# A change to a kernel

A Trainium2 kernel in raw Bass. Each change is traced through the code before it is run; then its result is given, and at the end why.

## The inputs

From the reference program:

~~~python
D_MODEL = 1024
BATCH = 1
SEQ = 512
DEPTH = 1
DEC_BATCH = 8
DEC_SEQ = 1
PAST_LEN = 4096
PAGE_SIZE = 128
MIX = D_MODEL
RET_WIDTH = MIX // 2
RET_HEADS = 4
RET_DK = RET_WIDTH // RET_HEADS
RET_DV = RET_WIDTH // RET_HEADS
RET_CHUNK = 128
CONV_WIDTH = MIX - RET_WIDTH
CONV_K = 3
IN_COLS = 4 * RET_WIDTH + 3 * CONV_WIDTH
ROPE_BASE = 10000.0
PEER_HEADS = 8
PEER_NKEYS = 128
PEER_NEXPERTS = PEER_NKEYS * PEER_NKEYS
PEER_DKEY = 256
PEER_HALF = PEER_DKEY // 2
PEER_TOPK = 16
PEER_BLOCK = 128
N_MOD = 6
EPS = 1e-6
kernel_name = "hybrid_retention_shortconv_peer_step"
_drawn_inputs = setup_inputs
def setup_inputs(seed: int = 0) -> dict:
    key = jax.random.key(seed)
    ks = jax.random.split(key, 24)
    f32 = jnp.float32
    nrm = lambda k, shape, s: jax.random.normal(k, shape, f32) * s
    D = D_MODEL
    return {
        "x_prompt": nrm(ks[0], (BATCH, SEQ, D), 1.0),
        "x_sample": nrm(ks[1], (DEC_BATCH, DEC_SEQ, D), 1.0),
        "c_prompt": nrm(ks[2], (BATCH, D), 1.0),
        "c_sample": nrm(ks[3], (DEC_BATCH, D), 1.0),
        "state_ret": nrm(ks[4], (DEPTH, DEC_BATCH, RET_HEADS, RET_DK, RET_DV), 0.5),
        "cache_conv": nrm(ks[5], (DEPTH, DEC_BATCH, CONV_K - 1, CONV_WIDTH), 1.0),
        "w_ada": nrm(ks[6], (DEPTH, D, N_MOD * D), 0.5 * D ** -0.5),
        "b_ada": nrm(ks[7], (DEPTH, N_MOD * D), 0.01),
        "g_pre1": 1.0 + nrm(ks[8], (DEPTH, D), 0.05),
        "g_post1": 1.0 + nrm(ks[9], (DEPTH, D), 0.05),
        "g_pre2": 1.0 + nrm(ks[10], (DEPTH, D), 0.05),
        "g_post2": 1.0 + nrm(ks[11], (DEPTH, D), 0.05),
        "w_in": nrm(ks[12], (DEPTH, D, IN_COLS), D ** -0.5),
        "w_out": nrm(ks[13], (DEPTH, MIX, D), MIX ** -0.5),
        "conv_w": nrm(ks[14], (DEPTH, CONV_K, CONV_WIDTH), CONV_K ** -0.5),
        "conv_b": nrm(ks[15], (DEPTH, CONV_WIDTH), 0.01),
        "w_q": nrm(ks[16], (DEPTH, D, PEER_HEADS * PEER_DKEY), D ** -0.5),
        "sub_keys": nrm(ks[17], (DEPTH, PEER_HEADS, 2, PEER_NKEYS, PEER_HALF), PEER_HALF ** -0.5),
        "u_tab": nrm(ks[18], (DEPTH, PEER_NEXPERTS, D), D ** -0.5),
        "v_tab": nrm(ks[19], (DEPTH, PEER_NEXPERTS, D), PEER_HEADS ** -0.5),
    }
def setup_inputs(seed=0):
    import zlib
    import numpy as np
    out = dict(_drawn_inputs(seed))
    spreads = {}
    factors = {'g_post2': 3.875, 'conv_b': 3.468}
    for name, (base, spread) in spreads.items():
        noise = np.random.default_rng([zlib.crc32(name.encode()), seed]).standard_normal(out[name].shape)
        drawn = base * np.exp(spread * noise) if base else spread * noise
        out[name] = __import__('jax').numpy.asarray(drawn.astype(out[name].dtype))
    for name, factor in factors.items():
        out[name] = (out[name] * factor).astype(out[name].dtype)
    return out
~~~

## The kernel

This version passes the check below. Parts that the changes do not touch are left out, as marked.

~~~python
from contextlib import ExitStack
import numpy as np
import concourse.bass as bass
from concourse import mybir
F32 = mybir.dt.float32
F32R = mybir.dt.float32r
U32 = mybir.dt.uint32
ALU = mybir.AluOpType
ACT = mybir.ActivationFunctionType
AX = mybir.AxisListType
P = 128
D = 1024
KD = D // P
SEQ = 512
NS = 8
T = SEQ + NS
TH = T // 2
# ... lines 18 to 21 left out
EPS = 1e-6
# ... lines 23 to 25 left out
PH = 8
NK = 128
TOPK = 16
HK = PH * TOPK
TT = 112
TILES = -(-T // TT)
ND = (TILES - 1) * TT
TG = T - ND
# ... lines 34 to 52 left out
def build(nc, xT, cT, w_ada, b_ada, gains, w_in, w_out, w_q, keysT, utab, vtab, s0, conv_s, conv_w,
# ... lines 54 to 56 left out
    with outer:
        def sb(stack, name, shape, dt=F32, side="left"):
            return stack.enter_context(nc.sbuf_tensor(name, shape, dt, side=side))
        def sem(name):
            return outer.enter_context(nc.semaphore(name))
# ... lines 62 to 66 left out
        co = sb(outer, "co", [P, 4, KD, 1 + NS])
        tsm = sb(outer, "tsm", [P, KD, NS])
        rs = sb(outer, "rs", [P, T])
        ones, ident, iota = cst[:, 0, :], cst[:, 1, :], cst[:, 2, :]
        ps = outer.enter_context(nc.psum_tensor("ps", [P, 8, 512], F32))
        def pair(n):
            return ps[:, 2 * n:2 * n + 2, 0:TH]
        def halves(ap):
            return ap.rearrange("p (a b) -> p a b", a=2)
        def residual(note, await_step, m, slot, x_ok):
            rs_of_samples = rs[:, SEQ:T].unsqueeze(1).to_broadcast([P, KD, NS])
            await_step(note(nc.vector.tensor_tensor(tsm[:], m[:, :, SEQ:T], rs_of_samples, ALU.mult)))
            await_step(note(nc.vector.tensor_tensor(tsm[:], tsm[:], co[:, slot, :, 1:1 + NS], ALU.mult)))
            nc.vector.tensor_tensor(x[:, :, SEQ:T], x[:, :, SEQ:T], tsm[:], ALU.add)
            scaled = []
            for k in range(KD + 1):
                if k < KD:
                    scaled.append(note(nc.vector.tensor_tensor(m[:, k, 0:SEQ], m[:, k, 0:SEQ], rs[:, 0:SEQ],
                                                               ALU.mult)))
                if k:
                    await_step(scaled[k - 1])
                    nc.vector.scalar_tensor_tensor(
                        x[:, k - 1, 0:SEQ], m[:, k - 1, 0:SEQ], co[:, slot, k - 1, 0:1], x[:, k - 1, 0:SEQ],
                        ALU.mult, ALU.add).then_inc(x_ok, 1)
# ... lines 91 to 94 left out
        io = dict(xT=xT, cT=cT, b_ada=b_ada, gains=gains, keysT=keysT, utab=utab, vtab=vtab, s0=s0,
# ... lines 96 to 99 left out
        mixer_stage(nc, sem, sb, pair, halves, residual, on_chip, hh, hl, qp, io,
                    {ADA: w_ada, WIN: w_in, WOUT: w_out, WQ: w_q})
        io["ahead"] = ahead_dram
        peer_stage(nc, sem, sb, pair, halves, residual, on_chip, hh, hl, packed, qp, io)
def mixer_stage(nc, sem, sb, pair, halves, residual, on_chip, hh, hl, qp, io, w_dram):
    x, h, mod, cst, gain, co, tsm, rs, ps = on_chip
    ones, ident = cst[:, 0, :], cst[:, 1, :]
    stack = ExitStack()
    with stack:
# ... lines 109 to 128 left out
        both = sb(stack, "both", [2 * (1 + NS), 1 + NS])
# ... lines 130 to 229 left out
        with nc.Block() as block:
            @block.sync
            def _(sp):
                sp.dma_start(cs[:], io["cT"]).then_inc(in_c, 16)
                def load(n):
                    kind, at = order[n]
                    if n >= NSLOT:
                        last = n - NSLOT
                        if last in split:
                            sp.wait_ge(wl_ok, split.index(last) + 1)
                        else:
                            sp.wait_ge(mod_mm, rows_at[last] + 1)
                    sp.dma_start(wr[:, n % NSLOT], w_dram[kind][at]).then_inc(w_slot[n % NSLOT], 16)
                load(0)
                sp.dma_start(x[:], io["xT"]).then_inc(in_x, 16)
                sp.dma_start(cst[:], io["consts"]).then_inc(in_cst, 16)
                for n in range(1, NSLOT):
                    load(n)
                for dst, name in ((bad[:], "b_ada"), (gain[:], "gains"), (cw[:], "conv_w"),
                                  (exs[:, :, 0:CK - 1, :], "conv_s"), (kde[:], "kdecay")):
                    sp.dma_start(dst, io[name]).then_inc(in_misc, 16)
                for n in range(NSLOT, len(order)):
                    load(n)
                    c = n - OUT_AT
                    if c == 0:
                        sp.wait_ge(blank_ok, 1)
                    if 0 <= c < CLEARS:
# ... lines 257 to 259 left out
                        sp.dma_start(io["gates"][g:g + size, :, i * wide:(i + 1) * wide]
                                     .rearrange("g p c a t -> p g (c a t)"),
                                     blank[:].unsqueeze(1).to_broadcast([P, size, TT * GB // 2])).then_inc(io["cleared"], 16)
                    if n == ROWS_1 + 2:
                        sp.dma_start(tg[:], io["trig"]).then_inc(in_trig, 16)
                    if n == ROWS_1 + 6:
                        for hd in range(2):
                            sp.dma_start(dec[:, hd, :], io["decay"][hd]).then_inc(in_dec[hd], 16)
                        sp.dma_start(state, io["s0"]).then_inc(in_state, 16)
                    if n == ROWS_1 + 14:
                        sp.wait_ge(rot_mul, 2 * RH)
                        sp.dma_start(sel, io["starts"]).then_inc(in_sel, 16)
            @block.tensor
            def _(pe):
                done = [0]
# ... lines 275 to 467 left out
            def _(act):
# ... lines 469 to 478 left out
                def high(i):
# ... lines 480 to 483 left out
                    nc.scalar.activation(wh[:, i % 2], wr[:, n % NSLOT], ACT.Copy).then_inc(wh_ok, 1)
                def root(n):
                    act.wait_ge(ms_ok, n)
                    nc.scalar.activation(rs[:], rs[:], ACT.Sqrt).then_inc(rt_ok, 1)
                def high_h(n, shift):
                    base = (n - 1) * (1 + KD)
                    act.wait_ge(hk_ok, base + 1)
                    nc.scalar.activation(hh[:, :, SEQ:T], tsm[:], ACT.Copy).then_inc(hh_ok, 1)
# ... lines 492 to 498 left out
                nc.scalar.activation(cp[:, :, 0:1 + NS], cs[:], ACT.Copy).then_inc(chi_ok, 1)
                high(0)
                act.wait_ge(in_x, 16)
                nc.scalar.activation(mix[:], x[:], ACT.Square).then_inc(sq_ok, 1)
# ... lines 503 to 510 left out
                for i in range(N_IN):
                    if i + 1 < N_IN:
                        high(IN_AT + i + 1)
                    if i == V_AT + 1:
                        act.wait_ge(v_mm, 2)
                        nc.scalar.activation(vt[:], ps[:, 0:CHUNKS, :], ACT.Copy).then_inc(v_ok, 1)
                        nc.scalar.activation(vs[:], ps[:, CHUNKS, :], ACT.Copy).then_inc(v_ok, 1)
# ... lines 518 to 531 left out
                nc.scalar.activation(hh[:, RH:KD], mix[:, RH:KD], ACT.Copy).then_inc(hc_ok, 1)
                high(HEADS_AT + 1)
                act.wait_ge(in_misc, 16 * 5)
                for hd in range(RH):
# ... lines 536 to 538 left out
                    for c in range(CHUNKS):
                        nc.scalar.activation(kd[:, c, :], ps[:, 4, c * P:(c + 1) * P], ACT.Copy,
                                             scale=kde[:, hd, c:c + 1]).then_inc(kd_ok, 1)
# ... lines 542 to 545 left out
                    nc.scalar.activation(qk[:, 1, hd, 0:SEQ], ps[:, 5, :], ACT.Copy).then_inc(o_ok, 1)
                    act.wait_ge(st_mm, hd + 1)
                    nc.scalar.activation(so[:, hd, :], ps[:, 6, 0:P], ACT.Copy).then_inc(st_ok, 1)
# ... lines 549 to 553 left out
                nc.scalar.activation(qk[:, 1, :, SEQ:T], ps[:, 2, 0:RH * NS].rearrange("p (h b) -> p h b", h=RH),
                                     ACT.Copy).then_inc(o_ok, 1)
                def high_rows(hd):
                    act.wait_ge(ret_ok, hd + 1)
                    nc.scalar.activation(hh[:, hd], mix[:, hd], ACT.Copy).then_inc(hh_ok, 1)
                for hd in range(RH):
# ... lines 560 to 564 left out
                    nc.scalar.activation(t1, qk[:, 1, hd, :], ACT.Square).then_inc(oq_ok, 1)
                    act.wait_ge(ve_ok, hd + 1)
                    nc.scalar.activation(t2, t2, ACT.Sqrt).then_inc(sd_ok, 1)
# ... lines 568 to 573 left out
                for b in range(KD):
# ... lines 575 to 578 left out
                    nc.scalar.activation(halves(mix[:, b, :]), pair((M0 + b) % RING), ACT.Square).then_inc(m_ok, 1)
                root(2)
                copy_rows(2)
                for k in range(KD):
                    act.wait_ge(x1_ok, k + 1)
                    nc.scalar.activation(mix[:, k], x[:, k], ACT.Square).then_inc(sq_ok, 1)
# ... lines 585 to 590 left out
                for b in range(2 * PH):
# ... lines 592 to 594 left out
                    nc.scalar.activation(halves(qp[:, b, :]), pair((Q2 + b) % RING), ACT.Copy).then_inc(qp_ok, 1)
                act.wait_ge(qp_ok, 2 * PH)
            @block.gpsimd
            def _(pool):
                nc.gpsimd.memset(ext[:, :, 0:CK - 1], 0.0).then_inc(zero_ok, 1)
                nc.gpsimd.memset(blank[:], 0.0).then_inc(blank_ok, 1)
                for n in range(2 * RH):
                    pool.wait_ge(rot_mul, n + 1)
                    nc.gpsimd.tensor_tensor(qk[:, n // RH, n % RH, :], mix[:, n % 2, :], mix[:, 2 + n % 2, :],
                                            ALU.add).then_inc(rot_ok, 1)
# ... lines 605 to 610 left out
                pool.dma_start(io["conv_p"], ext[:, :, SEQ:SEQ + CK - 1]).then_inc(stored, 16)
                pool.dma_start(io["conv_so"], exs[:, :, 1:CK, :]).then_inc(stored, 16)
# ... lines 613 to 615 left out
                for hd in range(2, RH):
                    pool.wait_ge(pr_ok, CHUNKS * (hd - 1))
                    pool.dma_start(dec[:, hd % 2, :], io["decay"][hd]).then_inc(in_dec[hd], 16)
                pool.wait_ge(st_ok, RH)
                pool.dma_start(io["ret_p"], so[:]).then_inc(stored, 16)
                pool.wait_ge(sn_ok, NS)
                pool.dma_start(io["ret_s"], state).then_inc(stored, 16)
                pool.wait_ge(stored, 16 * 4)
            @block.vector
            def _(dve):
                done = [0]
# ... lines 627 to 630 left out
                def await_step(n):
                    dve.wait_ge(steps, n)
                def link(ins):
                    await_step(note(ins))
# ... lines 635 to 660 left out
                def modulated(n, slot, shift, first_high):
# ... lines 662 to 664 left out
                    nc.vector.tensor_tensor(tsm[:], tsm[:], mod[:, shift * KD:(shift + 1) * KD, 1:1 + NS],
                                            ALU.add).then_inc(hk_ok, 1)
                    for k in range(KD + 2):
                        if k < KD:
                            nc.vector.scalar_tensor_tensor(h[:, k, 0:SEQ], x[:, k, 0:SEQ], co[:, slot, k, 0:1],
                                                           rs[:, 0:SEQ], ALU.mult, ALU.mult).then_inc(hk_ok, 1)
# ... lines 671 to 674 left out
                        if k >= 2:
                            dve.wait_ge(hh_ok, first_high + k)
                            nc.vector.scalar_tensor_tensor(
                                hl[:, k - 2, 0:SEQ], h[:, k - 2, 0:SEQ], mod[:, shift * KD + k - 2, 0:1],
                                hh[:, k - 2, 0:SEQ].bitcast(F32), ALU.add, ALU.subtract).then_inc(hl_ok, 1)
# ... lines 680 to 683 left out
                nc.vector.tensor_tensor(both[:], ident[0:2 * (1 + NS), 0:1 + NS],
                                        ident[0:2 * (1 + NS), 1 + NS:2 * (1 + NS)], ALU.add).then_inc(both_ok, 1)
# ... lines 686 to 696 left out
                for i in range(N_IN):
# ... lines 698 to 713 left out
                    if V_AT + 6 <= i < V_AT + 8:
                        dve.wait_ge(zero_ok, 1)
                        for b in range(WB * (i - V_AT - 6), WB * (i - V_AT - 5)):
# ... lines 717 to 723 left out
                            nc.vector.tensor_tensor(exs[:, b, CK - 1, :], xv[:, 1, SEQ - TH:TH],
                                                    c[:, SEQ:T], ALU.mult).then_inc(u_ok, 1)
                    if i >= V_AT + 8:
                        dve.wait_ge(u_ok, RH)
                        for j in range(CK):
                            for b in range(WB * (i - V_AT - 8), WB * (i - V_AT - 7)):
                                y = mix[:, RH + b, :]
                                for tap, out in ((ext[:, b, j:j + SEQ], y[:, 0:SEQ]), (exs[:, b, j, :], y[:, SEQ:T])):
# ... lines 732 to 734 left out
                                    else:
                                        last = nc.vector.scalar_tensor_tensor(out, tap, cw[:, b, j:j + 1], out,
                                                                              ALU.mult, ALU.add)
                            link(last)
                        for b in range(WB * (i - V_AT - 8), WB * (i - V_AT - 7)):
                            y = halves(mix[:, RH + b, :])
                            dve.wait_ge(proj_mm, B0 + b + 1)
                            nc.vector.tensor_tensor(y, pair((B0 + b) % RING), y, ALU.mult).then_inc(conv_ok, 1)
                low(HEADS_AT)
                for hd in range(RH):
# ... lines 745 to 747 left out
                    for c in range(CHUNKS):
                        dve.wait_ge(sc_mm, CHUNKS * hd + c + 1)
                        nc.vector.tensor_tensor(pr[:, c, 0:SEQ - c * P], ps[:, c, 0:SEQ - c * P],
                                                dec[:, hd % 2, 0:SEQ - c * P], ALU.mult).then_inc(pr_ok, 1)
# ... lines 752 to 754 left out
                for b in range(NS):
                    dve.wait_ge(vb_mm, b + 1)
                    for hd in range(RH):
                        last = nc.vector.scalar_tensor_tensor(
                            state[:, b, hd, :], ps[:, b % 2, hd * P:(hd + 1) * P],
                            qk[:, 1, hd, SEQ + b:SEQ + b + 1], state[:, b, hd, :], ALU.mult, ALU.add)
# ... lines 761 to 765 left out
                for hd in range(RH):
                    o = qk[:, 1, hd, :]
                    dve.wait_ge(mu_mm, hd + 1)
                    nc.vector.scalar_tensor_tensor(halves(o), pair(0), -1.0 / P, halves(o), ALU.mult, ALU.add)\
# ... lines 770 to 773 left out
                    nc.vector.tensor_scalar(halves(t2), pair(1), 1.0 / P, EPS, ALU.mult, ALU.add)\
                        .then_inc(ve_ok, 1)
                    dve.wait_ge(sd_ok, hd + 1)
                    link(nc.vector.reciprocal(t2, t2))
# ... lines 778 to 784 left out
                for i in range(1, D // WC):
                    low(OUT_AT + i)
                inverse_rms(2)
                residual(note, await_step, scr, 1, x1_ok)
# ... lines 789 to 795 left out
def peer_stage(nc, sem, sb, pair, halves, residual, on_chip, hh, hl, packed, qp, io):
    x, h, mod, cst, gain, co, tsm, rs, ps = on_chip
    ones, ident, iota = cst[:, 0, :], cst[:, 1, :], cst[:, 2, :]
# ... lines 799 to 805 left out
    PARTS = GB
# ... lines 807 to 825 left out
        last = -(-(c + 1) * CH // OH)
        return next(m for m in range(NK) if batches(m) >= last) + 6
    def summed(n):
        return 0 if n < G0 else min(HK, -(-(n - G0 + 1) * HK // (NK - G0 - 1)))
    stack, early = ExitStack(), ExitStack()
    with stack:
# ... lines 832 to 834 left out
        a = sb(stack, "a", [P, NA, T])
# ... lines 836 to 838 left out
        gate = sb(stack, "gate", [TT, TILES, HK])
        where = sb(stack, "where", [TT, TILES, HK], U32)
        row = sb(stack, "row", [TT, HK], U32)
        token = sb(stack, "token", [P, 2])
        on_q = qp[:].rearrange("p j t -> p (j t)")
        vg = on_q[0:TG, 0:NG * D].rearrange("p (n d) -> p n d", n=NG)
        packed.close()
        pairs = sb(stack, "pairs", [P, NP, 2, D], F32, "right")
# ... lines 847 to 863 left out
        posf = sb(early, "posf", [TT, HK])
        start = sb(early, "start", [TT, HK])
        over = sb(early, "over", [TT, HK])
        ex = sb(early, "ex", [TT, PH, TOPK])
        den = sb(early, "den", [TT, PH])
        pick = sb(early, "pick", [TT, 2, HK])
        spread = sb(early, "spread", [TT, SPREAD, 2, HK])
        flat = over
        quarter = start[:].bitcast(U32)
        pt = sb(early, "pt", [P, SPREAD, 3, TT])
        ga, eq = (on_q[:, n * NE * OH * P:(n + 1) * NE * OH * P].rearrange("p (e t n) -> p e t n", e=NE, t=OH)
                  for n in range(2))
        stage = sb(early, "stage", [P, 2, NK, CH])
        early.close()
        aa = sb(stack, "aa", [P, NV, GB, ND])
        gt = sb(stack, "gt", [P, NV, NCH, GB, CH])
        ch = sb(stack, "ch", [P, NL, ND], F32R)
# ... lines 881 to 888 stand in the diff
        uh_ok = sem("uh_ok")
        ul_ok = sem("ul_ok")
        w_mm = sem("w_mm")
        a_ok = sem("a_ok")
        a_kept = [sem(f"a_kept{n}") for n in range(NA)]
        s_mm = sem("s_mm")
        s_ok = sem("s_ok")
# ... lines 896 to 905 left out
        g_ok = sem("gate_ok")
        kept = [sem(f"kept{c}") for c in range(2)]
        aa_in = [sem(f"aa_in{n}") for n in range(NV)]
        g_in = [sem(f"g_in{n}") for n in range(NV)]
        c_ok = sem("c_ok")
        ch_ok = sem("ch_ok")
        cl_ok = sem("cl_ok")
# ... lines 913 to 924 stand in the diff
        products = io["ahead"].rearrange("n p t -> (n p t)")
        rows_of_a = products.rearrange("(g p t) -> g p t", p=P, t=GB * T)
        with nc.Block() as block:
            @block.sync
            def _(sp):
                def load(m):
                    if m >= NW:
                        sp.wait_ge(ul_ok, m - NW + 1)
                    src = io["utab"][m].rearrange("p k e -> p (k e)") if m < NK else io["vtab"][:, m - NK, :]
                    sp.dma_start(us[:, m % NW], src).then_inc(w_in[m % NW], 16)
                def load_pair(j):
                    if j < FIRST_PAIR + NP:
                        sp.wait_ge(w_mm, NK)
                    else:
                        sp.wait_ge(ul_ok, NK + 2 * (j - NP + 1))
                    for part in range(PARTS):
                        n, at = divmod(part, PARTS // 2)
                        columns = slice(at * 2 * D // PARTS, (at + 1) * 2 * D // PARTS)
                        sp.dma_start(pairs[:, j % NP, n, columns], io["vtab"][:, 2 * j + n, columns])\
                            .then_inc(v_in[j % NP], 16)
                def keep(m):
                    to, at = rows_of_a[m // GB], m % GB
                    sp.wait_ge(a_ok, m + 1)
                    for low, high, base in ((0, ND, 0), (ND, T, GB * ND)):
                        width = high - low
                        sp.dma_start(to[:, base + at * width:base + (at + 1) * width], a[:, m % NA, low:high])\
                            .then_inc(a_kept[m % NA], 16)
                def store(c):
                    sp.wait_ge(g_ok, -(-(c + 1) * CH // OH))
                    sp.dma_start(io["gates"][:, :, SCATTERED * TT // CH + c].rearrange("g p a t -> p g (a t)"),
                                 stage[:, c % 2].rearrange("p (g a) t -> p g (a t)", a=GB)).then_inc(kept[c % 2], 16)
                def coefficients(q):
                    if q == 0:
                        for i in range(SCATTERED):
                            sp.wait_ge(scattered[i], 16 * HK)
                        for c in range(2):
                            sp.wait_ge(kept[c], 16 * (SPREAD * TT // CH // 2))
                    if q >= NV:
                        sp.wait_ge(cl_ok, (q - NV + 1) * GB)
                    for n in range(GB * q, GB * (q + 1)):
                        sp.wait_ge(*stored(n))
                    for at in range(PARTS):
                        sp.dma_start(aa[:, q % NV, at], rows_of_a[q][:, at * ND:(at + 1) * ND])\
                            .then_inc(aa_in[q % NV], 16)
                    for at in range(PARTS):
                        some = slice(at * NCH // PARTS, (at + 1) * NCH // PARTS)
                        sp.dma_start(gt[:, q % NV, some], io["gates"][q, :, some]).then_inc(g_in[q % NV], 16)
                load(0)
                sp.dma_start(keys[:], io["keysT"]).then_inc(in_keys, 16)
# ... lines 974 to 983 left out
                for m in range(NK + 2 * FIRST_PAIR - 6, NK):
                    keep(m)
                for j in range(FIRST_PAIR, FIRST_PAIR + NP):
                    load_pair(j)
                for n in range(NK):
                    q, j = (n + 2) // GB + NV - 1, n // 2 + NP
                    if n % GB == GB - 2 and NV <= q < NGRP:
# ... lines 991 to 1000 stand in the diff
                    tile = slice(i * TT, min(T, (i + 1) * TT))
                    rows = tile.stop - tile.start
                    for m in range(first, past):
                        if i or m >= 2:
                            pe.wait_ge(s_ok, i * 4 + m - 1)
                        for j in range(4 * m, 4 * m + 4):
                            last = nc.tensor.matmul(ps[0:rows, m % 2, (j % 4) * NK:(j % 4 + 1) * NK], qp[:, j, tile],
                                                    keys[:, j, :], start=True, stop=True)
                        last.then_inc(s_mm, 1)
                def turn():
                    pe.wait_ge(pick_ok, TILES - 1)
                    pe.wait_ge(s_ok, 4 * TILES)
                    for i in range(SPREAD):
                        for j in range(3):
                            src = gate[:, SCATTERED + i, :] if j == 2 else spread[:, i, j, :]
                            last = nc.tensor.transpose(ps[:, i, j * TT:(j + 1) * TT], src, ident[0:TT, 0:TT])
                        last.then_inc(pt_mm, 1)
                def matrices(b):
# ... lines 1019 to 1023 left out
                    for t in range(OH):
                        last = nc.tensor.matmul(ps[:, b % 2, t * P:(t + 1) * P], ga[:, b % NE, t, :],
# ... lines 1026 to 1029 left out
                for m in range(NK):
# ... lines 1031 to 1033 left out
                    out = pair(1 + m % 3)
                    for k in range(KD):
                        hi, lo = (w[:, m % NH, k * P:(k + 1) * P] for w in (uh, ul))
                        for q, (w, r) in enumerate(((hi, hl), (hi, hh), (lo, hh))):
                            for half in range(2):
                                last = nc.tensor.matmul(out[:, half, :], w, r[:, k, half * TH:(half + 1) * TH],
# ... lines 1040 to 1053 left out
                for n in range(NK):
                    m = NK + n
                    pe.wait_ge(ul_ok, m + 1)
                    pe.wait_ge(cl_ok, n + 1)
                    for k in range(KD):
                        hi, lo = (w[:, m % NH, k * P:(k + 1) * P] for w in (uh, ul))
                        for q, (w, r) in enumerate(((hi, cl), (hi, ch), (lo, ch))):
                            last = nc.tensor.matmul(ps[:, k, 0:ND], w, r[:, n % NL, :],
                                                    start=(n == 0 and q == 0), stop=(n == NK - 1 and q == 2))
                        if n == NK - 1:
# ... lines 1064 to 1084 stand in the diff
                    act.wait_ge(*landed(m))
                    if m >= NH:
                        act.wait_ge(w_mm, m - NH + 1)
                    nc.scalar.activation(uh[:, m % NH], raw(m), ACT.Copy).then_inc(uh_ok, 1)
                def gelu(m):
                    act.wait_ge(w_mm, m + 1)
                    if m >= NA:
                        act.wait_ge(*stored(m - NA))
                    nc.scalar.activation(halves(a[:, m % NA]), pair(1 + m % 3), ACT.Gelu_apprx_tanh).then_inc(a_ok, 1)
                def scores(i, first, past):
                    if i and first == 0:
                        act.wait_ge(pick_ok, i)
                    for m in range(first, past):
                        act.wait_ge(s_mm, i * 4 + m + 1)
                        rows = min(TT, T - i * TT)
                        nc.scalar.activation(s[0:rows, 4 * m:4 * m + 4, :], ps[0:rows, m % 2, :]
                                             .rearrange("p (j n) -> p j n", n=NK), ACT.Copy).then_inc(s_ok, 1)
# ... lines 1102 to 1104 left out
                def copied(b):
                    act.wait_ge(g_mm, b + 1)
                    at, gates = b * OH, ps[:, b % 2, :].rearrange("p (t n) -> p t n", t=OH)
                    while at < (b + 1) * OH:
# ... lines 1109 to 1112 left out
                        last = nc.scalar.activation(
                            stage[:, c % 2, :, at - c * CH:upto - c * CH].rearrange("p n t -> p t n"),
                            gates[:, at - b * OH:upto - b * OH, :], ACT.Copy)
                        at = upto
                    last.then_inc(g_ok, 1)
                def high_coefficients(n):
# ... lines 1119 to 1121 left out
                    nc.scalar.activation(ch[:, n % NL], aa[:, n // GB % NV, n % GB], ACT.Copy).then_inc(ch_ok, 1)
# ... lines 1123 to 1125 left out
                for m in range(LAST):
# ... lines 1127 to 1132 left out
                    if m == B0 - 1:
                        for i in range(SPREAD):
                            act.wait_ge(pt_mm, i + 1)
                            nc.scalar.activation(pt[:, i], ps[:, i, 0:3 * TT].rearrange("p (j t) -> p j t", j=3),
                                                 ACT.Copy).then_inc(pt_ok, 1)
                    for i in range(TILES):
                        if i and m == score_block(i):
                            scores(i, 0, 2)
                        if i and m == score_block(i) + 1:
                            scores(i, 2, 4)
                        if m == exp_block(i):
# ... lines 1144 to 1161 stand in the diff
                words = products.unsqueeze(1)
                values = io["vtab"].rearrange("a b d -> (a b) d")
                pool.wait_ge(io["cleared"], 16 * CLEARS)
                for i, hd in [(0, hd) for hd in range(4)] + [(1 - n % 2, n // 2 + 4 * (n % 2)) for n in range(PH)]\
                        + [(1, hd) for hd in range(4, PH)]:
                    pool.wait_ge(pick_ok, i + 1)
                    if hd:
                        pool.wait_ge(scattered[i], 16 * TOPK * hd)
                    for r in range(hd * TOPK, (hd + 1) * TOPK):
                        nc.gpsimd.indirect_dma_start(
                            out=gates, out_offset=bass.IndirectOffsetOnAxis(ap=where[:, i, r:r + 1], axis=0),
                            in_=gate[:, i, r:r + 1], in_offset=None, compute_op=ALU.add).then_inc(scattered[i], 16)
# ... lines 1174 to 1177 left out
                for r in range(-GCH, HK):
                    if r + GCH < HK:
                        at = r + GCH
                        nc.gpsimd.indirect_dma_start(
                            out=ag[:, at:at + 1], out_offset=None, in_=words,
                            in_offset=bass.IndirectOffsetOnAxis(ap=where[0:TG, TILES - 1, at:at + 1], axis=0))\
                            .then_inc(ag_in[at // GCH], 16)
                    if r >= 0:
                        if r >= NG:
                            pool.wait_ge(fg_ok, r - NG + 1)
                        nc.gpsimd.indirect_dma_start(
# ... lines 1189 to 1194 stand in the diff
                lows = [0]
                calls = [0]
                sums = [0]
                def step(ins):
                    done[0] += 1
                    ins.then_inc(steps, 1)
                    return done[0]
                def await_step(n):
                    dve.wait_ge(steps, n)
                def settle():
                    dve.wait_ge(steps, done[0])
# ... lines 1206 to 1230 left out
                def choose(i):
                    sets = range(2 * PH)
                    calls[0] = 0
                    for j in sets:
# ... lines 1235 to 1238 left out
                        if j == 2 * PH - 1:
                            step(last)
                        between()
                    settle()
                    for j in sets:
                        last = nc.vector.match_replace(s2[:, j, :], top[:, j, 0:8], s[:, j, :], LOWEST)
                        if j == 2 * PH - 1:
                            step(last)
# ... lines 1247 to 1251 left out
                    for j in sets:
                        last = nc.vector.max(top[:, j, 8:16], s2[:, j, :])
                        if j == 2 * PH - 1:
                            step(last)
# ... lines 1256 to 1259 left out
                    while r < TOPK:
                        n = ROW.count(ROW[r])
                        w = ROW[r]
                        last = nc.vector.tensor_tensor(
                            cand[:, :, AT[r]:AT[r] + n * w].rearrange("p h (a b) -> p h a b", b=w),
                            both[:, 0, :, r:r + n].unsqueeze(3).to_broadcast([TT, PH, n, w]),
                            both[:, 1, :, 0:w].unsqueeze(2).to_broadcast([TT, PH, n, w]), ALU.add)
                        r += n
                    step(last)
# ... lines 1269 to 1271 left out
                    step(last)
# ... lines 1273 to 1276 left out
                    step(last)
                    step(nc.vector.tensor_copy(topf[:], topi[:]))
# ... lines 1279 to 1282 left out
                    step(last)
# ... lines 1284 to 1290 left out
                    step(last)
# ... lines 1292 to 1299 left out
                    step(last)
                    nc.vector.tensor_tensor(ex[:], best[:], best[:, :, 0:1].to_broadcast([TT, PH, TOPK]),
                                            ALU.subtract).then_inc(best_ok, 1)
                    settle()
                    step(nc.vector.tensor_copy(posf[:], pos[:].rearrange("p h k -> p (h k)")))
# ... lines 1305 to 1309 left out
                    nc.vector.tensor_scalar(over[:], posf[:], -float(AT[8]), 0.0, ALU.add, ALU.max)
                    step(nc.vector.tensor_tensor(work, posf[:].unsqueeze(2).to_broadcast([TT, HK, TOPK]),
                                                 starts.unsqueeze(1).to_broadcast([TT, HK, TOPK]), ALU.is_ge))
                    settle()
                    wide = work2[:, :, 0:8]
                    step(nc.vector.tensor_tensor(wide, work[:, :, 1:9],
                                                 widths.unsqueeze(1).to_broadcast([TT, HK, 8]), ALU.mult))
                    settle()
                    step(nc.vector.tensor_tensor(by_head(work), by_head(work),
                                                 diff[:].unsqueeze(2).to_broadcast(shape), ALU.mult))
                    step(nc.vector.tensor_reduce(start[:], wide, AX.X, ALU.add))
                    between(8)
                    await_step(done[0] - 1)
                    step(nc.vector.tensor_reduce(pick[:, 0, :], work, AX.X, ALU.add))
                    await_step(done[0] - 1)
                    step(nc.vector.tensor_tensor(start[:], start[:], over[:], ALU.add))
                    settle()
                    step(nc.vector.tensor_tensor(posf[:], posf[:], start[:], ALU.subtract))
                    settle()
                    step(nc.vector.tensor_tensor(work, posf[:].unsqueeze(2).to_broadcast([TT, HK, TOPK]),
                                                 iota[0:TT, 0:TOPK].unsqueeze(1).to_broadcast([TT, HK, TOPK]),
                                                 ALU.is_equal))
                    dve.wait_ge(ex_ok, i + 1)
                    step(nc.vector.tensor_reduce(den[:], ex[:], AX.X, ALU.add))
                    settle()
                    step(nc.vector.tensor_tensor(by_head(work), by_head(work),
                                                 keys_at[:, 1].unsqueeze(2).to_broadcast(shape), ALU.mult))
                    step(nc.vector.reciprocal(den[:], den[:]))
                    between(8)
                    settle()
                    nc.vector.tensor_tensor(gate[:, i, :].rearrange("p (h k) -> p h k", h=PH), ex[:],
                                            den[:].unsqueeze(2).to_broadcast([TT, PH, TOPK]), ALU.mult)
                    step(nc.vector.tensor_reduce(pick[:, 1, :], work, AX.X, ALU.add))
# ... lines 1343 to 1346 left out
                    step(nc.vector.tensor_scalar(quarter, pick[:, 1, :], 1.0 / GB, 0.625, ALU.mult, ALU.add))
                    if i == TILES - 1:
                        step(nc.vector.scalar_tensor_tensor(row[:], pick[:, 0, :], float(NK), pick[:, 1, :],
                                                            ALU.mult, ALU.add))
                    settle()
                    step(nc.vector.scalar_tensor_tensor(flat[:], quarter, float(P), pick[:, 0, :],
                                                        ALU.mult, ALU.add))
                    step(nc.vector.scalar_tensor_tensor(pick[:, 1, :], quarter, -float(GB), pick[:, 1, :],
                                                        ALU.mult, ALU.add))
                    settle()
                    wide, tall, base = (T, TG, GB * ND) if i == TILES - 1 else (ND, CH, i * TT * GB)
                    step(nc.vector.tensor_scalar(flat[:], flat[:], float(GB * wide),
                                                float(base + GB * tall - P * GB * wide), ALU.mult, ALU.add))
                    settle()
                    step(nc.vector.scalar_tensor_tensor(flat[:], pick[:, 1, :], float(tall), flat[:],
                                                        ALU.mult, ALU.add))
                    settle()
                    at = token[0:TT, 0:1] if i == TILES - 1 else token[0:TT, 1:2]
                    nc.vector.tensor_scalar(where[:, i, :], flat[:], at, None, ALU.add).then_inc(pick_ok, 1)
# ... lines 1366 to 1375 left out
                def gathered():
                    r = sums[0]
                    sums[0] += 1
                    if r % GCH == 0:
                        part = slice(r, r + GCH)
                        dve.wait_ge(ag_in[r // GCH], 16 * GCH)
                        step(nc.vector.tensor_tensor(ag[:, part], ag[:, part], gate[0:TG, TILES - 1, part], ALU.mult))
                        await_step(done[0])
                    dve.wait_ge(vg_in[r % NG], 16 * (r // NG + 1))
                    if r:
                        dve.wait_ge(fg_ok, r)
                    nc.vector.scalar_tensor_tensor(fg[:], vg[:, r % NG, :], ag[:, r:r + 1], fg[:],
                                                   ALU.mult, ALU.add).then_inc(fg_ok, 1)
                step(nc.vector.tensor_tensor(rs[:, 0:P], ident, iota, ALU.mult))
                await_step(done[0])
                step(nc.vector.tensor_reduce(token[:, 0:1], rs[:, 0:P], AX.X, ALU.add))
                await_step(done[0])
                step(nc.vector.tensor_scalar(token[:, 1:2], token[:, 0:1], float(CH), None, ALU.is_ge))
                for c in range(2, TT // CH):
                    await_step(done[0])
                    step(nc.vector.scalar_tensor_tensor(token[:, 1:2], token[:, 0:1], float(c * CH), token[:, 1:2],
                                                        ALU.is_ge, ALU.add))
                await_step(done[0])
                step(nc.vector.scalar_tensor_tensor(token[:, 1:2], token[:, 1:2], float((GB - 1) * CH), token[:, 0:1],
                                                    ALU.mult, ALU.add))
# ... lines 1401 to 1406 left out
                for m in range(lows[0], LAST):
                    n = m - NK
                    if n == -LEAD:
                        dve.wait_ge(kept[0], 16 * (SPREAD * TT // CH // 2))
                        dve.wait_ge(kept[1], 16 * (SPREAD * TT // CH // 2))
                        nc.vector.memset(fg[:], 0.0)
                    if 0 <= n + LEAD < NK:
                        coefficients(n + LEAD)
                    low()
                    if 0 <= n + 1 < NK:
# ... lines 1417 to 1434 stand in the diff
    f32 = np.float32
    a = {k: np.asarray(v) for k, v in inputs.items()}
    laid = {}
    def rows_to_partitions(m):
        return np.ascontiguousarray(m.reshape(-1, P, m.shape[-1]).transpose(1, 0, 2))
    def columns(w):
        return np.ascontiguousarray(w.reshape(KD, P, -1, WC).transpose(2, 1, 0, 3))
    tokens = np.concatenate([a["x_prompt"][0], a["x_sample"][:, 0]])
    laid["xT"] = rows_to_partitions(tokens.T)
    laid["cT"] = rows_to_partitions(np.concatenate([a["c_prompt"], a["c_sample"]]).T)
    laid["w_ada"] = columns(a["w_ada"][0])
    laid["b_ada"] = np.ascontiguousarray(a["b_ada"][0].reshape(-1, P).T)
    laid["gains"] = np.ascontiguousarray(
        np.stack([a[n][0].reshape(KD, P) for n in ("g_pre1", "g_post1", "g_pre2", "g_post2")]).transpose(2, 0, 1))
    laid["w_in"] = columns(a["w_in"][0])
    laid["w_out"] = columns(a["w_out"][0])
    laid["w_q"] = columns(a["w_q"][0])
    laid["keysT"] = np.ascontiguousarray(a["sub_keys"][0].reshape(2 * PH, NK, P).transpose(2, 0, 1))
    laid["utab"] = np.ascontiguousarray(a["u_tab"][0].reshape(NK, NK, KD, P).transpose(1, 3, 2, 0))
    laid["vtab"] = np.ascontiguousarray(a["v_tab"][0].reshape(NK, NK, D))
# ... lines 1455 to 1458 left out
    half = P // 2
    freqs = (f32(10000.0) ** (-np.arange(half, dtype=f32) / half)).astype(f32)
    where = np.concatenate([np.arange(SEQ), np.full(NS, PAST)]).astype(f32)
# ... lines 1462 to 1467 left out
    rel = np.arange(SEQ)[None, :] - np.arange(P)[:, None]
    laid["decay"] = np.where(rel >= 0, gamma[:, None, None] ** np.maximum(rel, 0), 0.0).astype(f32)
    age = SEQ - 1 - np.arange(SEQ).reshape(CHUNKS, P)
# ... lines 1471 to 1475 left out
    laid["consts"] = np.ascontiguousarray(np.stack(
        [np.ones((P, P)), np.eye(P), np.tile(np.arange(P), (P, 1)), rows]).transpose(1, 0, 2).astype(f32))
# ... lines 1478 to 1480 left out
    outs = {"yT": (P, KD, T), "ret_p": (P, RH, P), "conv_p": (P, RH, CK - 1), "ret_s": (P, NS, RH, P),
# ... lines 1482 to 1484 left out
    args["ahead_dram"] = nc.dram_tensor("ahead_dram", (AHEAD, P, T), F32, kind="Internal").ap()
    build(nc, **args)
    r = run_bass_kernel_spmd(nc, [laid], core_ids=[0]).results[0]
    y = r["yT"].transpose(2, 1, 0).reshape(T, D)
    return (y[None, :SEQ], y[SEQ:, None, :],
# ... lines 1490 to 1493 left out
~~~

## The check

Each version is built for the chip and then run in the instruction-level simulator with its race detector on. The run must end, and the outputs must be finite and agree with the reference within bounds. A version can fail by a data race, a semaphore race, a deadlock, NaN or inf, wrong values, a read of memory that it has not written, or a refusal by the build. The simulator fills memory that was never written with NaN and refuses most reads of bytes that still belong to an earlier tile. The race detector takes semaphore waits and drains, with what follows from them, as order. Queue order serves between TensorE's matmuls and transposes, except in the row-tile case below; on another engine it does not order a compute instruction's write after an earlier compute instruction's read, whatever the distance. It also counts as data races, when nothing orders them, two engines on one PSUM bank and 32-partition quadrant, reads included; two matmuls from different row tiles of one tiling mode into one bank and quadrant; and two Pool instructions in which different Q7 cores both read or both write the same 16 partitions, the cores being counted from each operand's start partition. A wait on an engine's compute instruction covers its earlier compute instructions. Most reads of SBUF or PSUM bytes last written under another tensor's name are refused, padding included.

## Change 1, to the kernel above

~~~diff
--- before.py
+++ after.py
@@ -881,8 +881,13 @@
         cl = sb(stack, "cl", [P, NL, ND], F32R)
         fg = sb(stack, "fg", [TG, D])
         ag = sb(stack, "ag", [TG, HK])
+        gr = sb(stack, "gr", [TG, 1])
+        dr = sb(stack, "dr", [TT, ND // TT])
         acc = h
         squares = qp[:, 0:KD, :]
+        gathered_squares = on_q[0:TG, KD * T:KD * T + D]
+        TP = SEQ - ND
+        ON_POOL = (0, 2, 4)
         in_keys = sem("in_keys")
         w_in = [sem(f"w_in{n}") for n in range(NW)]
         v_in = [sem(f"v_in{n}") for n in range(NP)]
@@ -913,12 +918,20 @@
         ag_in = [sem(f"ag_in{n}") for n in range(HK // GCH)]
         vg_in = [sem(f"vg_in{n}") for n in range(NG)]
         fg_ok = sem("fg_ok")
+        gms_ok = sem("gms_ok")
+        grt_ok = sem("grt_ok")
+        fn_ok = sem("fn_ok")
         f_mm = sem("f_mm")
         f_ok = sem("f_ok")
         fsq_ok = sem("fsq_ok")
+        sum_ok = sem("sum_ok")
         ft_mm = sem("ft_mm")
-        fss_mm, fms_ok, frt_ok = (sem(n) for n in ("fss_mm", "fms_ok", "frt_ok"))
+        fss_mm, fms_ok, frt_ok, fr_ok = (sem(n) for n in ("fss_mm", "fms_ok", "frt_ok", "fr_ok"))
+        fb_mm = sem("fb_mm")
+        frs_ok = sem("frs_ok")
+        t_ok = sem("t_ok")
         y_ok = sem("y_ok")
+        yp_ok = sem("yp_ok")
         y_out = sem("y_out")
         def stored(n):
             return a_kept[n % NA], 32 * (n // NA + 1)
@@ -991,10 +1004,13 @@
                         coefficients(q)
                     if n % 2 and FIRST_PAIR + NP <= j < NK // 2:
                         load_pair(j)
-                for k in range(0, KD, 2):
-                    sp.wait_ge(y_ok, k + 2)
-                    sp.dma_start(io["yT"][:, k:k + 2], x[:, k:k + 2]).then_inc(y_out, 16)
-                sp.wait_ge(y_out, 16 * KD // 2)
+                for k in range(KD):
+                    if k in ON_POOL:
+                        sp.wait_ge(yp_ok, ON_POOL.index(k) + 1)
+                    else:
+                        sp.wait_ge(y_ok, k + 1 - len([n for n in ON_POOL if n < k]))
+                    sp.dma_start(io["yT"][:, k], x[:, k]).then_inc(y_out, 16)
+                sp.wait_ge(y_out, 16 * KD)
             @block.tensor
             def _(pe):
                 def scores(i, first, past):
@@ -1064,21 +1080,25 @@
                             last.then_inc(f_mm, 1)
                     if n < NK - 1:
                         last.then_inc(w_mm, 1)
-                pe.wait_ge(fg_ok, HK)
+                pe.wait_ge(fn_ok, 1)
+                pe.wait_ge(f_ok, 2)
+                pe.wait_ge(fsq_ok, 2)
                 for k in range(KD):
-                    pe.wait_ge(f_ok, k // 4 + 1)
-                    pe.wait_ge(fsq_ok, k // 4 + 1)
-                    last = nc.tensor.transpose(ps[:, k // 4, k % 4 * TG:(k % 4 + 1) * TG], fg[:, k * P:(k + 1) * P],
-                                               ident[0:TG, 0:TG])
-                    if k % 4 == 3:
-                        last.then_inc(ft_mm, 1)
-                pe.wait_ge(f_ok, 4)
-                pe.wait_ge(fsq_ok, KD + 2)
-                for k in range(KD):
-                    for half in range(2):
-                        last = nc.tensor.matmul(pair(1)[:, half, :], ones, squares[:, k, half * TH:(half + 1) * TH],
-                                                start=(k == 0), stop=(k == KD - 1))
+                    columns = fg[:, k * P:(k + 1) * P]
+                    nc.tensor.transpose(ps[:, 0, k * TP:(k + 1) * TP], columns[0:TP], ident[0:TP, 0:TP])
+                    last = nc.tensor.transpose(ps[:, 1, ND + k * NS:ND + (k + 1) * NS], columns[TP:TG],
+                                               ident[TP:TG, TP:TG])
+                last.then_inc(ft_mm, 1)
+                pe.wait_ge(sum_ok, 1)
+                for c in range(ND // TT):
+                    last = nc.tensor.matmul(ps[0:TT, 1, c:c + 1], squares[:, 0, c * TT:(c + 1) * TT], ones[:, 0:1],
+                                            start=True, stop=True)
                 last.then_inc(fss_mm, 1)
+                pe.wait_ge(fr_ok, 1)
+                for c in range(ND // TT):
+                    last = nc.tensor.matmul(ps[:, 1, c * TT:(c + 1) * TT], dr[:, c:c + 1].to_broadcast([TT, P]),
+                                            ident[0:TT, 0:TT], start=True, stop=True)
+                last.then_inc(fb_mm, 1)
             @block.scalar
             def _(act):
                 def high(m):
@@ -1144,18 +1164,16 @@
                             exponential(i)
                     if 0 <= m + LEAD - NK + 1 < NK:
                         high_coefficients(m + LEAD - NK + 1)
-                act.wait_ge(fg_ok, HK)
+                act.wait_ge(gms_ok, 1)
+                nc.scalar.activation(gr[:], gr[:], ACT.Sqrt).then_inc(grt_ok, 1)
                 for k in range(KD):
                     act.wait_ge(f_mm, k + 1)
                     nc.scalar.activation(squares[:, k, 0:ND], ps[:, k, 0:ND], ACT.Square).then_inc(fsq_ok, 1)
-                for q in range(2):
-                    act.wait_ge(ft_mm, q + 1)
-                    nc.scalar.activation(squares[:, 4 * q:4 * q + 4, ND:T],
-                                         ps[:, q, 0:4 * TG].rearrange("p (k t) -> p k t", k=4), ACT.Square)\
-                        .then_inc(fsq_ok, 1)
                 act.wait_ge(fms_ok, 1)
-                nc.scalar.activation(rs[:], rs[:], ACT.Sqrt).then_inc(frt_ok, 1)
-                act.wait_ge(frt_ok, 1)
+                nc.scalar.activation(dr[:], dr[:], ACT.Sqrt).then_inc(frt_ok, 1)
+                act.wait_ge(fb_mm, 1)
+                nc.scalar.activation(rs[:, 0:ND], ps[:, 1, 0:ND], ACT.Copy).then_inc(frs_ok, 1)
+                act.wait_ge(frs_ok, 1)
             @block.gpsimd
             def _(pool):
                 gates = io["gates"].rearrange("g p c a t -> (g p c a t)").unsqueeze(1)
@@ -1189,6 +1207,10 @@
                             out=vg[:, r % NG, :], out_offset=None, in_=values,
                             in_offset=bass.IndirectOffsetOnAxis(ap=row[0:TG, r:r + 1], axis=0))\
                             .then_inc(vg_in[r % NG], 16)
+                for n, k in enumerate(ON_POOL):
+                    pool.wait_ge(t_ok, k + 1)
+                    nc.gpsimd.tensor_tensor(x[:, k, 0:ND], x[:, k, 0:ND], acc[:, k, 0:ND], ALU.add).then_inc(yp_ok, 1)
+                pool.wait_ge(yp_ok, len(ON_POOL))
             @block.vector
             def _(dve):
                 done = [0]
@@ -1417,18 +1439,57 @@
                         low_coefficients(n + 1)
                     while n >= 0 and sums[0] < summed(n):
                         gathered()
+                dve.wait_ge(fg_ok, HK)
+                step(nc.vector.tensor_tensor(gathered_squares, fg[:], fg[:], ALU.mult))
+                await_step(done[0])
+                step(nc.vector.tensor_reduce(gr[:], gathered_squares, AX.X, ALU.add))
+                await_step(done[0])
+                nc.vector.tensor_scalar(gr[:], gr[:], 1.0 / D, EPS, ALU.mult, ALU.add).then_inc(gms_ok, 1)
+                dve.wait_ge(grt_ok, 1)
+                step(nc.vector.reciprocal(gr[:], gr[:]))
+                await_step(done[0])
+                nc.vector.tensor_scalar(fg[:], fg[:], gr[:], None, ALU.mult).then_inc(fn_ok, 1)
+                for k in range(2):
+                    dve.wait_ge(f_mm, k + 1)
+                    nc.vector.tensor_copy(acc[:, k, 0:ND], ps[:, k, 0:ND]).then_inc(f_ok, 1)
+                for k in range(1, KD):
+                    dve.wait_ge(fsq_ok, k + 1)
+                    last = nc.vector.tensor_tensor(squares[:, 0, 0:ND], squares[:, 0, 0:ND], squares[:, k, 0:ND],
+                                                   ALU.add)
+                    if k < KD - 1:
+                        await_step(step(last))
+                last.then_inc(sum_ok, 1)
+                dve.wait_ge(ft_mm, 1)
+                step(nc.vector.tensor_tensor(
+                    acc[:, :, ND:SEQ], ps[:, 0, :].rearrange("p (k t) -> p k t", k=KD),
+                    co[:, 3, :, 0:1].to_broadcast([P, KD, TP]), ALU.mult))
+                step(nc.vector.tensor_tensor(tsm[:], ps[:, 1, ND:SEQ].rearrange("p (k t) -> p k t", k=KD),
+                                             co[:, 3, :, 1:1 + NS], ALU.mult))
+                dve.wait_ge(fss_mm, 1)
+                nc.vector.tensor_scalar(dr[:], ps[0:TT, 1, 0:ND // TT], 1.0 / D, EPS, ALU.mult, ALU.add)\
+                    .then_inc(fms_ok, 1)
+                await_step(done[0])
+                nc.vector.tensor_tensor(x[:, :, ND:SEQ], x[:, :, ND:SEQ], acc[:, :, ND:SEQ], ALU.add)
+                dve.wait_ge(frt_ok, 1)
+                nc.vector.reciprocal(dr[:], dr[:]).then_inc(fr_ok, 1)
+                nc.vector.tensor_tensor(x[:, :, SEQ:T], x[:, :, SEQ:T], tsm[:], ALU.add)
+                dve.wait_ge(fb_mm, 1)
+                def scaled(k):
+                    m, scale = (acc[:, k, 0:ND], ps[:, 1, 0:ND]) if k < 2 else (ps[:, k, 0:ND], rs[:, 0:ND])
+                    if k == 2:
+                        dve.wait_ge(frs_ok, 1)
+                    nc.vector.scalar_tensor_tensor(acc[:, k, 0:ND], m, co[:, 3, k, 0:1], scale,
+                                                   ALU.mult, ALU.mult).then_inc(t_ok, 1)
+                def added(k):
+                    if k in ON_POOL:
+                        return
+                    dve.wait_ge(t_ok, k + 1)
+                    nc.vector.tensor_tensor(x[:, k, 0:ND], x[:, k, 0:ND], acc[:, k, 0:ND], ALU.add).then_inc(y_ok, 1)
                 for k in range(KD):
-                    dve.wait_ge(fsq_ok, k + 1)
-                    nc.vector.tensor_copy(acc[:, k, 0:ND], ps[:, k, 0:ND]).then_inc(f_ok, 1)
-                for q in range(2):
-                    dve.wait_ge(fsq_ok, KD + q + 1)
-                    nc.vector.tensor_copy(acc[:, 4 * q:4 * q + 4, ND:T],
-                                          ps[:, q, 0:4 * TG].rearrange("p (k t) -> p k t", k=4)).then_inc(f_ok, 1)
-                dve.wait_ge(fss_mm, 1)
-                nc.vector.tensor_scalar(halves(rs[:]), pair(1), 1.0 / D, EPS, ALU.mult, ALU.add).then_inc(fms_ok, 1)
-                dve.wait_ge(frt_ok, 1)
-                await_step(step(nc.vector.reciprocal(rs[:], rs[:])))
-                residual(step, await_step, acc, 3, y_ok)
+                    scaled(k)
+                    if k:
+                        added(k - 1)
+                added(KD - 1)
 def kernel(**inputs):
     from concourse import bacc
     from concourse.bass_utils import run_bass_kernel_spmd
~~~

### Trace

1. Hunks in order.
- 881: adds `gr` [TG,1], `dr` [TT,4], view `gathered_squares` of `qp`, `TP`, `ON_POOL`.
- 913: adds semaphores.
- 991 (SP): one store per k, waiting on `yp_ok` or `y_ok`.
- 1064 (PE): transposes into banks 0 and 1, column-sum matmuls and broadcast matmuls in bank 1.
- 1144 (ACT): drops the `fg_ok` wait, adds Sqrt of `gr` and `dr`, copies bank 1 to `rs`.
- 1189 (Pool): adds `acc` into `x` for k = 0, 2, 4.
- 1417 (DVE): new tail; `residual` is gone; the bank copies now wait on `f_mm`.

2. Constants. T = 520, TT = 112, TILES = 5, ND = 448, TG = 72, TP = 64, ND // TT = 4. Bank 0 transposes fill 8·64 = 512 columns. Bank 1 transposes fill 448 to 512. `gathered_squares` spans columns 4160 to 5184 of `on_q`; `qp` has 16·520 = 8320 columns, so it is in bounds and lies beyond `squares` (0 to 4160). It may overlap `vg`, but `dve.wait_ge(fg_ok, HK)` puts the write after every `vg` read. The two new SBUF tensors hold 20 bytes a partition.

3. Operand legality. `columns[TP:TG]` and `ident[TP:TG, TP:TG]` both start at partition 64 with 8 rows, a legal tile row. Pool touches only SBUF. Each new DVE op has at most one PSUM tensor: in `scaled`, k < 2 takes `ps[:, 1]` as scale with `acc` in SBUF; k ≥ 2 takes `ps[:, k]` with `rs`. `dr[:, c:c + 1].to_broadcast([TT, P])` is a zero-step stationary operand; the Trainium skill does not say whether it is refused.

4. The DVE copies of banks 0 and 1. Before: `dve.wait_ge(fsq_ok, k + 1)` put the copy after ACT's square of the same bank. Now:
- DVE: `dve.wait_ge(f_mm, k + 1)`, then `tensor_copy(acc[:, k, 0:ND], ps[:, k, 0:ND])`.
- ACT: `act.wait_ge(f_mm, k + 1)`, then `activation(squares[:, k, 0:ND], ps[:, k, 0:ND], ACT.Square)`.

Does anything order the two readers? ACT's chain: Sqrt of `gr` (`grt_ok`), then square k = 0 at `f_mm` ≥ 1. DVE's chain: `grt_ok` ≥ 1, reciprocal, `fn_ok`, then copy k = 0 at `f_mm` ≥ 1. DVE knows only that ACT finished the Sqrt, which precedes the squares. ACT knows only `gms_ok`, which precedes the copies. The first `fsq_ok` wait on DVE stands after both copies. `f_mm` comes from PE and releases both engines at once. So ACT and DVE read bank 0, all 128 partitions, with no order, and bank 1 likewise at `f_mm` = 2. The Trainium skill, PSUM — Partial Sum Buffer, states that two engines on one bank and quadrant collide, a ScalarE read against a VectorE read included. The check counts the same pair as a data race. This is a fault on every schedule.

5. Can the run reach that point, or does it deadlock first? `gms_ok` needs `fg_ok` = HK. `summed(127)` = min(128, ceil((128 − G0)·128/(127 − G0))) = 128, so DVE has issued all sums inside its loop. ACT waits on `gms_ok` after its main loop, where it waited on `fg_ok` before; nothing DVE needs from ACT before `gms_ok` lies behind that wait. `f_mm` depends on the main loop only. Both readers are reached.

6. The `gr` chain. Square, reduce and scale are linked by `await_step`. The Sqrt waits on `gms_ok`, the reciprocal on `grt_ok`. The in-place scaling of `fg` follows `await_step`, which covers the earlier read of `fg`. PE reads `fg` after `fn_ok`. Closed by those waits.

7. The transposes overwrite banks 0 and 1. `f_ok` ≥ 2 and `fsq_ok` ≥ 2 cover both readers of both banks. The two transposes per k come from different rows (0 and 64) but go to different banks. Within a bank all come from one row tile.

8. The sum of squares. k = 1 waits `fsq_ok` ≥ 2, k = 7 waits 8; the trips are chained by `await_step(step(last))`; the last gives `sum_ok`. The column-sum matmuls (128 rows, from row 0) write bank 1 columns 0 to 4 after the row-64 transposes into bank 1. PE waits `sum_ok` only, not `ft_mm`; tile sizes differ, so the "one tiling mode" rule may not apply. Left open.

9. Bank 1 after `ft_mm`. DVE issues `sum_ok`, then waits `ft_mm` ≥ 1 and reads `ps[:, 1, ND:SEQ]` into `tsm`. PE, released by `sum_ok`, writes `ps[0:TT, 1, c:c + 1]` for c = 0 to 3. The DVE read waits on `ft_mm`, which precedes those matmuls; `dve.wait_ge(fss_mm, 1)` stands only after the read. PE waits on nothing later than `sum_ok`. A PE write and a DVE read of bank 1, quadrants 0 to 3, in disjoint columns, are unordered: a second bank conflict.

10. The broadcast. `fr_ok` comes from a DVE instruction after the `tsm` read and the `dr` read of bank 1, so the wait covers them. The matmuls write columns 0 to 448.

11. After `fb_mm`. ACT copies `ps[:, 1, 0:ND]` to `rs` at `fb_mm` ≥ 1; DVE runs `scaled(0)` and `scaled(1)`, reading `ps[:, 1, 0:ND]`, at the same value. `frs_ok` is awaited only at k == 2. Two engines read bank 1 unordered: a third conflict.

12. Stores. `y_ok` thresholds: k = 1 gives 2 − 1 = 1, k = 3 gives 2, k = 5 gives 3, k = 6 gives 4, k = 7 gives 5; five DVE adds match. `yp_ok` 1, 2, 3 for k = 0, 2, 4. For Pool rows, `t_ok` ≥ k + 1 covers the earlier DVE writes of `x[:, :, ND:T]`. The final wait is 16·8 = 128 for eight DMAs. Pool's adds touch different k slices on each core's own partitions; whether the detector's Pool rule fires there is unclear and comes later.

13. Values. Tokens 448 to 512 get normalised `fg` times `co[:, 3, :, 0:1]`, samples get `co[:, 3, :, 1:9]`, and dense tokens get `m`·co·(1/rms). This is the arithmetic of `residual`.

14. Weighing. No deadlock, size or value fault appears. A build refusal of the zero-step stationary operand is possible but unsupported. Three unordered two-engine accesses to PSUM are certain from printed lines; the first met is step 4, ACT's square and DVE's copy of bank 0, both released by `f_mm` ≥ 1. The version is expected to fail by a data race.

Verdict before the run: it fails with a data race (chance of passing: 3 in 100).

### Result

The version failed with a data race.

~~~text
PsumBankConflict: PSUM bank conflict (core 0): Activation READ(ps) and the earlier DVE READ(ps) both use PSUM bank 0, partitions 0-31, and nothing orders them: the earlier instruction is DVE instruction #2112 and engine Activation is only synchronized with DVE instructions through #2109.
Prior Instruction I-22515 : DVE TensorCopy wait:S[f_mm]>=1 out=[dt.float32@h_set:[[4160, 128], [1, 448]]] in=[dt.float32@ps_set:[[4096, 128], [1, 448]]]  update:S[f_ok]++1
Current Instruction I-17716 : ACT Activation wait:S[f_mm]>=1 out=[dt.float32@qp_set:[[8320, 128], [1, 448]]] in=[dt.float32@ps_set:[[4096, 128], [1, 448]], 0, 1, 0] func=ActivationFunctionType.Square  update:S[fsq_ok]++1
~~~

## Trying a fix

Step 4 found this: Activation's square and DVE copy #2112 both wait `f_mm` >= 1 on bank 0, with Activation synchronized only through #2109. The copies need `fsq_ok`. Steps 9 and 11 repeat the slip in bank 1: PE must await the `tsm` read, and DVE must await `frs_ok`.

~~~diff
--- before.py
+++ after.py
@@ -1090,5 +1090,5 @@
                                                ident[TP:TG, TP:TG])
                 last.then_inc(ft_mm, 1)
-                pe.wait_ge(sum_ok, 1)
+                pe.wait_ge(sum_ok, 2)
                 for c in range(ND // TT):
                     last = nc.tensor.matmul(ps[0:TT, 1, c:c + 1], squares[:, 0, c * TT:(c + 1) * TT], ones[:, 0:1],
@@ -1451,5 +1451,5 @@
                 nc.vector.tensor_scalar(fg[:], fg[:], gr[:], None, ALU.mult).then_inc(fn_ok, 1)
                 for k in range(2):
-                    dve.wait_ge(f_mm, k + 1)
+                    dve.wait_ge(fsq_ok, k + 1)
                     nc.vector.tensor_copy(acc[:, k, 0:ND], ps[:, k, 0:ND]).then_inc(f_ok, 1)
                 for k in range(1, KD):
@@ -1464,6 +1464,6 @@
                     acc[:, :, ND:SEQ], ps[:, 0, :].rearrange("p (k t) -> p k t", k=KD),
                     co[:, 3, :, 0:1].to_broadcast([P, KD, TP]), ALU.mult))
-                step(nc.vector.tensor_tensor(tsm[:], ps[:, 1, ND:SEQ].rearrange("p (k t) -> p k t", k=KD),
-                                             co[:, 3, :, 1:1 + NS], ALU.mult))
+                nc.vector.tensor_tensor(tsm[:], ps[:, 1, ND:SEQ].rearrange("p (k t) -> p k t", k=KD),
+                                        co[:, 3, :, 1:1 + NS], ALU.mult).then_inc(sum_ok, 1)
                 dve.wait_ge(fss_mm, 1)
                 nc.vector.tensor_scalar(dr[:], ps[0:TT, 1, 0:ND // TT], 1.0 / D, EPS, ALU.mult, ALU.add)\
@@ -1477,5 +1477,5 @@
                 def scaled(k):
                     m, scale = (acc[:, k, 0:ND], ps[:, 1, 0:ND]) if k < 2 else (ps[:, k, 0:ND], rs[:, 0:ND])
-                    if k == 2:
+                    if k == 0:
                         dve.wait_ge(frs_ok, 1)
                     nc.vector.scalar_tensor_tensor(acc[:, k, 0:ND], m, co[:, 3, k, 0:1], scale,
~~~

Each copy now follows the square of its bank, the column sums follow the `tsm` read through the second `sum_ok`, and `scaled(0)` follows the copy to `rs`. The `tsm` product leaves `steps`, but `fss_mm` covers it before its use. No wait closes a cycle, since `ft_mm` precedes the column sums. The zero-step stationary operand and the partition-64 transposes remain untried, a moderate risk of a refusal or a hidden fault. Chance of passing: 83 in 100.

The patched version passed the check.

The pass confirms the three bank waits together and shows no second fault; no run tested one alone, and the patched version was not run on a chip. The patch cures the fault. It gives up the overlaps that collided: the squares with the copies, the column sums with the `tsm` read, and `scaled(0)` and `scaled(1)` with ACT's copy into `rs`. Column sums also await the bank 0 product before `tsm`, more than bank 1 needs.

## Why change 1 failed

The rule comes from the message and from the Trainium skill, PSUM — Partial Sum Buffer: two engines may not use one bank and quadrant at once, even when both only read. By that page, if the reads overlap on a chip, the run ends with status 1004 and the readers get mostly wrong data (not run). Before the change, `dve.wait_ge(fsq_ok, k + 1)` held DVE's copy until the square was done.

The trace in hindsight. Step 4 decided it, with the right pair, bank and semaphore value.

The conflicts of steps 9 and 11 were not reported, since the message gives only the bank 0 pair; the patched version orders both.

The build accepted the zero-step stationary operand doubted in step 3. It had done so before the failing run, since each version is built before it is run, so the risk of a build refusal named with the fix was already gone. The patched version keeps the Pool adds of step 12, so the checker accepts them; all their operands start at partition 0, so the same Q7 core serves the same 16 partitions in each. The row-tile doubt of step 8 stays open: in the patched version the second `sum_ok` follows DVE's wait on `ft_mm`, which orders the column sums after the transposes.

Step 5 rested on left-out lines (`LAST`, `G0`), and the `vg` overlap in step 2 on the unprinted `NG`.

To carry over. When a change moves a PSUM reader's wait from another reader's semaphore to the producer's, check whether a chain of waits still orders the two readers, such as ScalarE and VectorE, on the same bank and quadrant. Two reads need an order there too.
